# A change to a kernel

A Trainium2 kernel in raw Bass. Each change is traced through the code before it is run; then its result is given, and at the end why.

## The inputs

From the reference program:

~~~python
D_MODEL = 1024
BATCH = 1
SEQ = 256
DEPTH = 1
CHUNK = 64
Q_BLOCK = 128
DSA_HEADS = 8
DSA_HEAD_DIM = D_MODEL // DSA_HEADS
IDX_HEADS = 8
IDX_DIM = 64
IDX_TOPK_MAX = 256
GLA_HEADS = 4
GLA_DK = D_MODEL // 2 // GLA_HEADS
GLA_DV = D_MODEL // GLA_HEADS
GATE_RANK = 16
GATE_TAU = 16.0
N_EXPERTS = 32
TOP_K = 4
D_FF = D_MODEL
SWIGLU_LIMIT = 7.0
SWIGLU_ALPHA = 1.702
EXPERT_BLOCK = 128
EPS = 1e-6
IN_SIZES = (DSA_HEADS * DSA_HEAD_DIM, DSA_HEADS * DSA_HEAD_DIM, DSA_HEADS * DSA_HEAD_DIM,
            IDX_HEADS * IDX_DIM, IDX_DIM, IDX_HEADS,
            GLA_HEADS * GLA_DK, GLA_HEADS * GLA_DK, GLA_HEADS * GLA_DV, GLA_HEADS * GLA_DV,
            GATE_RANK, D_MODEL, D_MODEL)
IN_WIDTH = sum(IN_SIZES)
kernel_name = 'hybrid_dsa_gla_moe_adaln_block'
_drawn_inputs = setup_inputs
def setup_inputs(seed: int = 0) -> dict:
    key = jax.random.key(seed)
    ks = jax.random.split(key, 24)
    D = D_MODEL
    def nrm(k, shape, scale):
        return jax.random.normal(k, shape, jnp.float32) * scale
    return {
        'x': nrm(ks[0], (BATCH, SEQ, D), 1.0),
        'c': nrm(ks[1], (BATCH, D), 1.0),
        'w_ada': nrm(ks[2], (DEPTH, D, 6 * D), D ** -0.5),
        'b_ada': nrm(ks[3], (DEPTH, 6 * D), 0.02),
        'norm1_g': 1.0 + nrm(ks[4], (DEPTH, D), 0.02),
        'w_in': nrm(ks[5], (DEPTH, D, IN_WIDTH), D ** -0.5),
        'w_gate_lr': nrm(ks[6], (DEPTH, GATE_RANK, GLA_HEADS * GLA_DK), GATE_RANK ** -0.5),
        'b_gate': nrm(ks[7], (DEPTH, GLA_HEADS * GLA_DK), 0.1),
        'gla_norm_g': 1.0 + nrm(ks[8], (DEPTH, GLA_DV), 0.02),
        'w_branch_a': nrm(ks[9], (DEPTH, DSA_HEADS * DSA_HEAD_DIM, D), (DSA_HEADS * DSA_HEAD_DIM) ** -0.5),
        'w_branch_b': nrm(ks[10], (DEPTH, GLA_HEADS * GLA_DV, D), (GLA_HEADS * GLA_DV) ** -0.5),
        'w_out': nrm(ks[11], (DEPTH, D, D), D ** -0.5),
        'norm2_g': 1.0 + nrm(ks[12], (DEPTH, D), 0.02),
        'router_w': nrm(ks[13], (DEPTH, D, N_EXPERTS), D ** -0.5),
        'router_b': nrm(ks[14], (DEPTH, N_EXPERTS), 0.01),
        'w_gate_up': nrm(ks[15], (DEPTH, N_EXPERTS, D, 2 * D_FF), D ** -0.5),
        'b_gate_up': nrm(ks[16], (DEPTH, N_EXPERTS, 2 * D_FF), 0.02),
        'w_down': nrm(ks[17], (DEPTH, N_EXPERTS, D_FF, D), D_FF ** -0.5),
        'b_down': nrm(ks[18], (DEPTH, N_EXPERTS, D), 0.02),
        'final_g': 1.0 + nrm(ks[19], (D,), 0.02),
    }
def setup_inputs(seed=0):
    import zlib
    import numpy as np
    out = dict(_drawn_inputs(seed))
    spreads = {}
    factors = {'gla_norm_g': 3.889,
     'b_gate_up': 6.732,
     'b_down': 8.0,
     'final_g': 7.897,
     'router_b': 3.764}
    for name, (base, spread) in spreads.items():
        noise = np.random.default_rng([zlib.crc32(name.encode()), seed]).standard_normal(out[name].shape)
        drawn = base * np.exp(spread * noise) if base else spread * noise
        out[name] = __import__('jax').numpy.asarray(drawn.astype(out[name].dtype))
    for name, factor in factors.items():
        out[name] = (out[name] * factor).astype(out[name].dtype)
    return out
~~~

## The kernel

This version passes the check below. Parts that the changes do not touch are left out, as marked.

~~~python
from contextlib import ExitStack
import concourse.bass as bass
from concourse import mybir
F32 = mybir.dt.float32
I32 = mybir.dt.int32
ALU = mybir.AluOpType
ACT = mybir.ActivationFunctionType
AX = mybir.AxisListType
ds = bass.ds
P = 128
CHUNK = 64
EPS = 1e-6
IDX_DIM = 64
GATE_TAU = 16.0
TOP_K = 4
LIMIT = 7.0
ALPHA = 1.702
# ... lines 18 to 24 stand in the diff
    + [("small", "A"), ("wi", "A"), ("qi0", "A"), ("qi1", "A"), ("z0", "A"), ("z1", "A"), ("qa0", "A"), ("qa1", "A")]
    + [("sx0", "A"), ("sx1", "A")] + [(f"sy{i}", "A") for i in range(4)] + [("qa2", "A"), ("qa3", "A")]
    + [("qb0", "V"), ("qb1", "V"), ("kb0", "V"), ("kb1", "V"), ("ka0", "A"), ("ka1", "A")]
    + [("kdT0", "A"), ("kdT1", "A"), ("AT", "A"), ("ka2", "A"), ("ka3", "A")]
    + [(f"vb{i}", "A") for i in range(4)] + [("s1a", "V"), ("s1b", "V"), ("va0", "A"), ("va1", "A")]
    + [("s2a", "V"), ("s2b", "V"), ("va2", "A"), ("va3", "A"), ("s3a", "V"), ("s3b", "V")]
    + [("lg0", "V"), ("lg1", "V"), ("gb0", "V"), ("gb1", "V"), ("pt0", "A"), ("pt1", "A"), ("lg2", "V"), ("lg3", "V")]
    + [("ya0", "A"), ("ya1", "A"), ("lg4", "V"), ("lg5", "V"), ("gb2", "V"), ("gb3", "V")]
    + [(f"pt{i}", "A") for i in range(2, 6)] + [(f"o{i}", "V") for i in range(4)] + [("ya2", "A"), ("ya3", "A")]
# ... lines 34 to 40 stand in the diff
TAKEN = [t for t in PLAN[:10] if t[0][:2] != "xT"] + [t for t in PLAN[:10] if t[0][:2] == "xT"] + PLAN[10:]
OUT_COUNT = {name: 1 + sum(1 for _, w in TAKEN[:n] if w == who) for n, (name, who) in enumerate(TAKEN)}
PIECES = (
    [("ada", i, f"ada{i}") for i in range(4)]
    + [("qi", 0, "qi1"), ("qa", 0, "qa1"), ("qa", 1, "qa3"), ("qb", 0, "qb1"), ("kb", 0, "kb1"), ("ka", 0, "ka1"),
# ... lines 46 to 51 left out
def hybrid_block(nc, x, c, w_ada, b_ada, norm1_g, w_in, w_gate_lr, b_gate, gla_norm_g, w_branch_a, w_branch_b, w_out,
                 norm2_g, router_w, router_b, w_gate_up, b_gate_up, w_down, b_down, final_g, out):
    _, T, D = x.shape
    TT, KT = T // P, D // P
    H = D // P
    IH = 8
    GH = 4
    DV = D // GH
    NCH = T // CHUNK
    RANK = w_gate_lr.shape[1]
    E = w_gate_up.shape[1]
    NA = w_ada.shape[2] // 512
    MAXB = E + T * TOP_K // SLOTS
    NP2 = 4
    assert TT == 2 and KT == 8 and D // GH // 2 == P and w_gate_lr.shape[2] == GH * P and E == 32
    sizes = dict(qa=D, ka=D, va=D, qi=IH * IDX_DIM, ki=IDX_DIM, wi=IH, qb=GH * P, kb=GH * P, vb=D, gb=D, lr=RANK, ga=D, gm=D)
# ... lines 68 to 76 left out
    with ExitStack() as ctx:
        KB = 1024
        base = 16512
        def sb(name, at_kb, shape, dt=F32):
            return nc.alloc_sbuf_tensor_at(name, shape, dt, offset=base + int(at_kb * KB))
        def sem(name):
            return ctx.enter_context(nc.semaphore(name))
# ... lines 84 to 90 stand in the diff
        ke = sb("ke", 80, [P, GH, T])
        kd = sb("kd", 84, [P, GH, T])
        kdt = sb("kdt", 88, [P, TT, GH * P])
        S = [None, sb("S1", 72, [P, GH * DV]), sb("S2", 84, [P, GH * DV]), sb("S3", 92, [P, GH * DV])]
        z = sb("z", 84, [P, GH * T])
# ... lines 96 to 100 left out
        xs = sb("xs", 104, [P, TT, D])
        hT = sb("hT", 112, [P, KT, T])
        h2 = sb("h2", 112, [P, TT, D])
        modp = [sb(f"modp{i}", 120 + 2 * i, [P, 512]) for i in range(4)]
        qaT = sb("qaT", 120, [P, H, T])
        gaT = sb("gaT", 120, [P, KT, T])
        junk = sb("junk", 120, [P, D])
        kaT = sb("kaT", 128, [P, H, T])
        gmT = sb("gmT", 128, [P, KT, T])
        va = sb("va", 136, [P, TT, D])
        mergedT = sb("mergedT", 136, [P, KT, T])
        yb = sb("yb", 144, [P, TT, D])
        xn = sb("xn", 152, [P, TT, D])
# ... lines 114 to 116 left out
        ybT = sb("ybT", 160, [P, KT, T])
        h2T = sb("h2T", 160, [P, KT, T])
        wgl = sb("wgl", 160, [RANK, GH * P])
        wsm = sb("wsm", 162, [P, KT, IDX_DIM + IH + RANK])
# ... lines 121 to 123 left out
        gt1 = sb("gt1", 168, [P, D])
        sc2g = sb("sc2g", 172, [P, D])
        sh2 = sb("sh2", 176, [P, D])
        gt2 = sb("gt2", 180, [P, D])
# ... lines 128 to 133 left out
        fgb = sb("fgb", 190, [P, D])
        ident = sb("ident", 194, [P, P])
        ones = sb("ones", 194.5, [P, P])
        inv32 = sb("inv32", 195, [P, P])
        stack = sb("stack", 197.0, [P, 32])
        before = sb("before", 195.5, [P, P])
# ... lines 140 to 146 stand in the diff
        m_at = [203.0]
        def small(name, shape, dt=F32):
            n = 1
            for s in shape[1:]:
                n *= s
            t = sb(name, m_at[0], shape, dt)
            m_at[0] += (n * 4 + 31) // 32 * 32 / KB
            assert base + m_at[0] * KB <= 229368
            return t
        ccol = small("ccol", [P, KT])
        csig = small("csig", [P, KT])
        g1 = small("g1", [P, KT])
        gain1 = small("gain1", [P, KT])
        shift1 = small("shift1", [P, KT])
        wis = small("wis", [P, TT, IH])
        bg = small("bg", [P, GH])
        gsum = small("gsum", [P, GH, NCH])
        decay = small("decay", [P, GH, NCH])
        top8 = [small(f"top8_{i}", [P, 8]) for i in range(2)]
        mx = small("mx", [P, 24])
        nmx = small("nmx", [P, 24])
        esum = small("esum", [P, 24])
        erec = small("erec", [P, 24])
        sq = small("sq", [P, 8])
        sqe = small("sqe", [P, 8])
        root = small("root", [P, 8])
        rs = small("rs", [P, 8])
        rt_a = small("rt_a", [P, 8])
        rt_b = small("rt_b", [P, 8])
# ... lines 176 to 181 left out
        wts = sb("wts", 154, [P, TT, E])
        slot_id = sb("slot_id", 154.25, [P, TT, E])
# ... lines 184 to 189 left out
        steps8 = sb("steps8", 156, [P, T // SLOTS])
        over = sb("over", 156.25, [P, E, T // SLOTS])
        rpart = sb("rpart", 158, [P, T])
        eof = small("eof", [1, MAXB + 1])
        need_w = small("need_w", [1, MAXB + 1])
        table_e = small("table_e", [1, MAXB + 1], I32)
        table_w = small("table_w", [1, MAXB + 1], I32)
        table_used = small("table_used", [1, E], I32)
        table_n = small("table_n", [1, 1], I32)
# ... lines 199 to 221 stand in the diff
        piece_in = [sem(f"piece_in{i}") for i in range(NP2)]
        x_in, c_in, g1_in, bada_in, wsm_in, wgl_in, misc_in, late_in = (
            sem(n) for n in ("x_in", "c_in", "g1_in", "bada_in", "wsm_in", "wgl_in", "misc_in", "late_in"))
        g2_in, fg_in = sem("g2_in"), sem("fg_in")
        pool_step, dve_step, act_step = sem("pool_step"), sem("dve_step"), sem("act_step")
        consts_ready, pick_ready = sem("consts_ready"), sem("pick_ready")
        gain1_ready = sem("gain1_ready")
        csig_ready, silc_ready, xss_ready, xvar_ready, xroot_ready, xn_ready = (
            sem(n) for n in ("csig_ready", "silc_ready", "xss_ready", "xvar_ready", "xroot_ready", "xn_ready"))
        softp_ready, gsum_ready, gexp_ready, gdiff_ready, gdec_ready, kd_ready = (
            sem(n) for n in ("softp_ready", "gsum_ready", "gexp_ready", "gdiff_ready", "gdec_ready", "kd_ready"))
        rel_used, at_masked, s_ready = sem("rel_used"), sem("at_masked"), sem("s_ready")
        nmx_ready, exp_ready, prob_ready, gsig_ready = sem("nmx_ready"), sem("exp_ready"), sem("prob_ready"), sem("gsig_ready")
        oss_ready, ovar_ready, oroot_ready, yb_ready = (sem(n) for n in ("oss_ready", "ovar_ready", "oroot_ready", "yb_ready"))
        merged_ready, x2_ready, x2ss_ready, x2var_ready, x2root_ready, h2_ready = (
            sem(n) for n in ("merged_ready", "x2_ready", "x2ss_ready", "x2var_ready", "x2root_ready", "h2_ready"))
        eofc_ready = sem("eofc_ready")
        rneg_ready, rexp_ready, chosen_ready, wts_ready, tables_ready = (
# ... lines 240 to 251 stand in the diff
            sem(n) for n in ("actT_full", "actT_out", "y_full", "y_out", "sc_full", "acc_out"))
        numbers_ready = sem("numbers_ready")
        iota_ready, add_done = sem("iota_ready"), sem("add_done")
        fss_ready, fvar_ready, froot_ready, fin_ready, stored = (
            sem(n) for n in ("fss_ready", "fvar_ready", "froot_ready", "fin_ready", "stored"))
        def tile(name):
            return bank[NUMBER[name] % 8]
        def wait_tile(eng, name):
            eng.wait_ge(tile_full, NUMBER[name] + 1)
        def wait_out(eng, name):
            eng.wait_ge(out_act if TAKER[name] == "A" else out_dve, OUT_COUNT[name])
        class Steps:
            def __init__(self, eng, own):
                self.eng, self.own, self.count, self.last = eng, own, {}, None
            def __call__(self, ins, signal=None):
                signal = signal or self.own
                ins.then_inc(signal, 1)
                self.count[signal.name] = self.count.get(signal.name, 0) + 1
                self.last = (signal, self.count[signal.name])
# ... lines 271 to 274 left out
        def _(sp):
            def load_expert_piece(e, j):
                if j < 8:
                    sp.dma_start(gu_slot[j][:], w_gate_up[0, e, j * P:(j + 1) * P, :] if isinstance(e, int) else
                                 w_gate_up[0, ds(e, 1), j * P:(j + 1) * P, :].rearrange("a p n -> p (a n)")).then_inc(gu_in[j], 16)
                elif j < 12:
                    i = j - 8
                    rows = slice(2 * i * P, 2 * (i + 1) * P)
                    sp.dma_start(dn_slot[i][:], w_down[0, e, rows, :].rearrange("(i p) n -> p i n", p=P) if isinstance(e, int) else
# ... lines 284 to 291 stand in the diff
                sp.dma_start(piece[n % NP2][:], piece_source(kind, i)).then_inc(piece_in[n % NP2], 16)
                if n == PIECE_NO["ada", 9]:
                    wait_tile(sp, "o3")
                    for j in (12, 8, 9, 10, 11):
                        load_expert_piece(0, j)
            for j in range(8):
                user = [last for n, (_, _, last) in enumerate(PIECES) if n % NP2 == j // 2][-1]
                wait_tile(sp, user)
                load_expert_piece(0, j)
            sp.wait_ge(tables_ready, 1)
            with sp.Fori(1, E) as e:
# ... lines 303 to 311 stand in the diff
            sp.wait_ge(fin_ready, TT)
            sp.dma_start(out[0].rearrange("(t p) n -> p t n", p=P), final[:]).then_inc(stored, 16)
            sp.wait_ge(stored, 16)
        @block.gpsimd
        def _(pool):
            step = Steps(pool, pool_step)
            step(nc.gpsimd.memset(ident[:], 0.0))
            step(nc.gpsimd.memset(ones[:], 1.0))
# ... lines 320 to 322 left out
            step(nc.gpsimd.iota(iota[:], [[1, SLOTS]], base=0, channel_multiplier=0, allow_small_or_imprecise_dtypes=True))
            step.settle()
            step(nc.gpsimd.affine_select(out=ident[:], in_=ident[:], compare_op=ALU.not_equal, fill=1.0, base=0,
# ... lines 326 to 334 left out
            step(nc.gpsimd.affine_select(out=before[:], in_=ones[:], compare_op=ALU.is_gt, fill=0.0, base=0,
# ... lines 336 to 339 left out
            wait_out(pool, "AT")
            for half in range(2):
                v = AT[64 * half:64 * half + 64, :].rearrange("p (c i) -> p c i", i=CHUNK)
                step(nc.gpsimd.affine_select(out=v, in_=v, compare_op=ALU.is_ge, fill=0.0, base=0,
# ... lines 344 to 349 stand in the diff
            step(nc.gpsimd.iota(number[:], [[0, 1]], base=0, channel_multiplier=1,
                                allow_small_or_imprecise_dtypes=True), numbers_ready)
        @block.scalar
        def _(act):
# ... lines 354 to 363 left out
            act.dma_start(gng[:], gla_norm_g[0:1, :].to_broadcast([P, DV])).then_inc(late_in, 16)
            act.dma_start(wr[:], router_w[0].rearrange("(k p) n -> p k n", p=P)).then_inc(late_in, 16)
            act.dma_start(rb[:], router_b[0:1, :]).then_inc(late_in, 16)
            act.dma_start(fgb[:], final_g.rearrange("(a n) -> a n", a=1).to_broadcast([P, D])).then_inc(fg_in, 16)
            def take(name, *ops):
                wait_tile(act, name)
                for n, (o, i, f, kw) in enumerate(ops):
                    ins = A(o, i, f, **kw)
                    if n == len(ops) - 1:
                        step(ins, out_act)
                    else:
                        step(ins)
# ... lines 376 to 382 left out
            for i in range(4):
                take(f"ada{i}", (modp[i][:], tile(f"ada{i}")[:], ACT.Copy, {}))
            act.wait_ge(gain1_ready, 1)
            for i in (1, 3):
                t, half = divmod(i, 2)
                take(f"xT{i}", *[(hT[:, k, t * P:(t + 1) * P], tile(f"xT{i}")[:, (k % 4) * P:(k % 4 + 1) * P], ACT.Identity,
                                  dict(scale=gain1[:, k:k + 1], bias=shift1[:, k:k + 1])) for k in range(4 * half, 4 * half + 4)])
            take("small", (kiT[:], tile("small")[:, 0:T], ACT.Copy, {}),
                 (lrT[:], tile("small")[0:RANK, T:2 * T], ACT.Copy, {}))
            take("wi", (wis[:].rearrange("p t h -> p (t h)"), tile("wi")[:, 0:TT * IH], ACT.Copy, dict(scale=float(IH) ** -0.5)))
            for i in range(2):
                take(f"qi{i}", (qiT[:, 2 * i:2 * i + 2, :].rearrange("p a b -> p (a b)"), tile(f"qi{i}")[:], ACT.Copy,
                                dict(scale=IDX_DIM ** -0.5)))
            act.wait_ge(misc_in, 16)
            for i in range(2):
                take(f"z{i}", *[(z[:, (2 * i + j) * T:(2 * i + j + 1) * T], tile(f"z{i}")[:, j * T:(j + 1) * T], ACT.Identity,
# ... lines 399 to 451 left out
            def take_ya(i):
                t, half = divmod(i, 2)
# ... lines 454 to 481 left out
            def take_sig(dst, kind, i):
                take(f"{kind}{i}", (dst[:, 2 * i:2 * i + 2, :].rearrange("p a b -> p (a b)"), tile(f"{kind}{i}")[:], ACT.Sigmoid, {}))
            def take_T(dst, kind, i):
                t, half = divmod(i, 2)
                take(f"{kind}{i}", (dst[:, 4 * half:4 * half + 4, t * P:(t + 1) * P],
                                    tile(f"{kind}{i}")[:].rearrange("p (h q) -> p h q", h=4), ACT.Copy, {}))
# ... lines 488 to 493 left out
            for r in range(8):
                if r >= 2:
                    wait_tile(act, f"ab{r - 2}")
                take(f"ap{r}", (modq[r % 2][:], tile(f"ap{r}")[:], ACT.Copy, {}))
            step(A(warm[:, 0:1], ident[:, 0:1], ACT.Sqrt))
            for i in range(4):
                cc, t = divmod(i, TT)
# ... lines 501 to 506 left out
            step(A(warm[:, 1:2], ident[:, 0:1], ACT.Exp))
            for i in range(4):
                take_T(h2T, "hh", i)
            take("rp", (rpart[:], tile("rp")[:, 0:T], ACT.Copy, {}))
# ... lines 511 to 537 stand in the diff
                step.settle()
            act.wait_ge(fvar_ready, 1)
            step(A(root[:, 0:TT], sqe[:, 0:TT], ACT.Sqrt), froot_ready)
        @block.vector
        def _(dve):
            V = nc.vector
            step = Steps(dve, dve_step)
            def chain(ins, signal=None):
                step(ins, signal)
                step.settle()
            def inverse_root(n, count, seen, var_ready, root_ready):
                dve.wait_ge(*seen)
                chain(V.tensor_scalar(sqe[:, 0:n], sq[:, 0:n], 1.0 / count, EPS, ALU.mult, ALU.add), var_ready)
# ... lines 551 to 554 left out
                chain(V.tensor_scalar(rt_b[:, 0:n], rt_b[:, 0:n], -0.5, 1.5, ALU.mult, ALU.add))
# ... lines 556 to 558 left out
            step(V.tensor_copy(silc[:], csig[:].unsqueeze(2).to_broadcast([P, KT, 32])), silc_ready)
            inverse_root(TT, D, (xss_ready, TT), xvar_ready, xroot_ready)
# ... lines 561 to 563 left out
            step(V.tensor_copy(shift1[:], tile("colA")[:, 0:KT]))
            dve.wait_ge(g1_in, 16)
            step(V.scalar_tensor_tensor(gain1[:, 0:4], tile("colA")[:, KT:KT + 4], 1.0, g1[:, 0:4], ALU.add, ALU.mult), out_dve)
            wait_tile(dve, "colB")
            chain(V.scalar_tensor_tensor(gain1[:, 4:8], tile("colB")[:, 0:4], 1.0, g1[:, 4:8], ALU.add, ALU.mult), out_dve)
            step(V.memset(primer[:, 0:1], 0.0), gain1_ready)
            for i in (0, 2):
                t, half = divmod(i, 2)
                wait_tile(dve, f"xT{i}")
                for j in range(4):
                    k = 4 * half + j
                    step(V.tensor_scalar(hT[:, k, t * P:(t + 1) * P], tile(f"xT{i}")[:, j * P:(j + 1) * P],
                                         gain1[:, k:k + 1], shift1[:, k:k + 1], ALU.mult, ALU.add), out_dve if j == 3 else None)
# ... lines 577 to 579 left out
            chain(V.tensor_tensor_scan(G[:], reset[:], z[:], 0.0, ALU.mult, ALU.add))
            Gc = G[:].rearrange("p (c i) -> p c i", i=CHUNK)
            chain(V.tensor_copy(gsum[:].rearrange("p h n -> p (h n)").unsqueeze(2), Gc[:, :, CHUNK - 1:CHUNK]), gsum_ready)
            step(V.tensor_tensor(softp[:].rearrange("p (c i) -> p c i", i=CHUNK),
                                 gsum[:].rearrange("p h n -> p (h n)").unsqueeze(2).to_broadcast([P, GH * NCH, CHUNK]), Gc,
# ... lines 585 to 604 left out
            for t in range(TT):
                src = score[t]
                for r in range(CHUNK // 8):
                    dst = work[t][r % 2]
# ... lines 609 to 624 left out
            def state(n):
                for half, name in enumerate((f"s{n}a", f"s{n}b")):
                    wait_tile(dve, name)
                    for j in range(2):
                        h = 2 * half + j
                        src = tile(name)[:, j * DV:(j + 1) * DV]
                        dst = S[n][:, h * DV:(h + 1) * DV]
                        signal = out_dve if j == 1 else None
# ... lines 633 to 661 left out
            def gate(i):
                cc, t = divmod(i, TT)
                dst = yb[:, t, 512 * cc:512 * cc + 512]
                dve.wait_ge(gsig_ready, i + 1)
                chain(V.tensor_tensor(dst, tile(f"gb{i}")[:], dst, ALU.mult), out_dve)
                dst = dst.rearrange("p (h v) -> p h v", h=2)
# ... lines 668 to 686 left out
            for i in range(4):
                t, half = divmod(i, 2)
                for j in range(2):
                    h = 2 * half + j
                    dst = yb[:, t, h * DV:(h + 1) * DV]
                    step(V.scalar_tensor_tensor(dst, tile(f"o{i}")[:, j * DV:(j + 1) * DV], rs[:, 2 * i + j:2 * i + j + 1], dst,
                                                ALU.mult, ALU.mult), out_dve if j == 1 else None)
            for r in range(8):
                dst = (gt1, sh2, sc2g, gt2)[r // 2][:, 512 * (r % 2):512 * (r % 2) + 512]
# ... lines 696 to 713 left out
            for i in range(4):
# ... lines 715 to 717 left out
                chain(V.tensor_tensor(tmp[:], tile(f"wo{i}")[:], gt1[:, 512 * cc:512 * cc + 512], ALU.mult), out_dve)
                chain(V.tensor_tensor(xv, xv, tmp[:], ALU.add), x2_ready)
            dve.wait_ge(x2ss_ready, 4)
            chain(V.tensor_tensor(sq[:, 0:TT], sq[:, 0:TT], sq[:, TT:2 * TT], ALU.add))
            inverse_root(TT, D, (x2ss_ready, 4), x2var_ready, x2root_ready)
            for t in range(TT):
                for half in range(2):
                    cols_ = slice(512 * half, 512 * half + 512)
                    chain(V.scalar_tensor_tensor(h2[:, t, cols_], xs[:, t, cols_], rs[:, t:t + 1], sc2g[:, cols_],
                                                 ALU.mult, ALU.mult))
                    step(V.tensor_tensor(h2[:, t, cols_], h2[:, t, cols_], sh2[:, cols_], ALU.add), h2_ready)
            step(V.memset(lg[:, :, E:E + TOP_K], PAD))
            wait_tile(dve, "rl")
            chain(V.tensor_copy(lg[:, :, 0:E], tile("rl")[:, 0:TT * E].rearrange("p (t e) -> p t e", e=E)), out_dve)
            for t in range(TT):
# ... lines 733 to 736 left out
                step(V.tensor_scalar(chosen[:, t, :], lgw[:, t, 0:E], GONE, None, ALU.is_equal), chosen_ready)
            for t in range(TT):
                dve.wait_ge(rexp_ready, t + 1)
                step.settle()
                chain(V.scalar_tensor_tensor(wts[:, t, :], eexp[:, t, :], 1.0, chosen[:, t, :], ALU.mult, ALU.mult,
                                             accum_out=rt_a[:, t:t + 1]))
                chain(V.reciprocal(rt_b[:, t:t + 1], rt_a[:, t:t + 1]))
                chain(V.tensor_scalar(wts[:, t, :], wts[:, t, :], rt_b[:, t:t + 1], None, ALU.mult), wts_ready)
            wait_tile(dve, "rt")
            counts = tile("rt")[:, TT * E:TT * E + E]
            dve.wait_ge(numbers_ready, 1)
            chain(V.tensor_tensor(over[:], counts.unsqueeze(2).to_broadcast([P, E, T // SLOTS]),
                                  steps8[:].unsqueeze(1).to_broadcast([P, E, T // SLOTS]), ALU.is_gt))
            chain(V.tensor_reduce(blocks[:], over[:], AX.X, ALU.add))
            chain(V.tensor_tensor_scan(cum[:], ones[:, 0:E], blocks[:], 0.0, ALU.mult, ALU.add))
            chain(V.tensor_scalar(le[:], cum[0:MAXB + 1, :], number[0:MAXB + 1, :], None, ALU.is_le))
            chain(V.tensor_reduce(eofc[:], le[:], AX.X, ALU.add), eofc_ready)
            chain(V.tensor_tensor(cumx[:], cum[:], blocks[:], ALU.subtract))
            for t in range(TT):
                chain(V.scalar_tensor_tensor(slot_id[:, t, :], cumx[:], float(SLOTS), tile("rt")[:, t * E:(t + 1) * E],
                                             ALU.mult, ALU.add), out_dve if t == 1 else None)
                chain(V.scalar_tensor_tensor(slot_id[:, t, :], slot_id[:, t, :], 1.0, chosen[:, t, :], ALU.add, ALU.mult))
                chain(V.tensor_scalar(slot_id[:, t, :], slot_id[:, t, :], -1.0, None, ALU.add))
            wait_tile(dve, "te")
            chain(V.tensor_scalar(eof[:], tile("te")[0:1, 0:MAXB + 1], float(E - 1), None, ALU.min), out_dve)
            step(V.tensor_copy(table_e[:], eof[:]))
            step(V.tensor_scalar(need_w[:], eof[:], 16.0, 16.0, ALU.mult, ALU.add))
            chain(V.tensor_scalar(usedf[:], cumx[0:1, :], 1.0, None, ALU.add))
# ... lines 765 to 801 stand in the diff
                chain(V.tensor_tensor(acc[:, t, :], acc[:, t, :], gt2[:], ALU.mult))
                chain(V.tensor_tensor(xs[:, t, :], xs[:, t, :], acc[:, t, :], ALU.add), add_done if t == 1 else None)
            inverse_root(TT, D, (fss_ready, TT), fvar_ready, froot_ready)
            dve.wait_ge(fg_in, 16)
# ... lines 806 to 810 left out
        def _(pe):
            M = nc.tensor.matmul
            filled = [0]
            def begin(name):
                assert PLAN[filled[0]][0] == name, (PLAN[filled[0]][0], name)
                if filled[0] >= 8:
                    wait_out(pe, PLAN[filled[0] - 8][0])
                filled[0] += 1
                return tile(name)
            def full(ins):
                ins.then_inc(tile_full, 1)
# ... lines 822 to 825 left out
            def modulation_part(name, a):
                w = arrived("ada", a)
                ps = begin(name)
                M(ps[0:32, :], pick[0:NA, a, :], bada[0:NA, :], start=True, stop=False)
                for r in range(2):
                    for q in range(4):
                        k = 4 * r + q
                        ins = M(ps[32 * q:32 * q + 32, :], silc[:, k, :], w[:, k, :], start=(r == 0 and q > 0), stop=(r == 1),
                                tile_position=(0, 32 * q))
                full(ins)
            def by_feature(kind, c, src):
                w = arrived(kind, c)
                for j in range(2):
                    ps = begin(f"{kind}{2 * c + j}")
                    for f in range(2):
                        for k in range(KT):
                            a = (2 * j + f) * P
                            ins = M(ps[:, f * T:(f + 1) * T], w[:, k, a:a + P], src[:, k, :], start=(k == 0), stop=(k == KT - 1))
                    full(ins)
            def by_token(kind, c, src):
                w = arrived(kind, c)
                for t in range(TT):
                    ps = begin(f"{kind}{2 * c + t}")
                    for k in range(KT):
                        ins = M(ps[:], src[:, k, t * P:(t + 1) * P], w[:, k, :], start=(k == 0), stop=(k == KT - 1))
# ... lines 851 to 867 left out
            for i in range(4):
                t, half = divmod(i, 2)
# ... lines 870 to 896 left out
            wait_out(pe, "small")
# ... lines 898 to 974 left out
            def attend(i):
                ps = begin(f"ya{i}")
                t, half = divmod(i, 2)
# ... lines 978 to 983 left out
                else:
                    wait_out(pe, f"pt{3 + 2 * half}")
# ... lines 986 to 1010 left out
            for i in range(4):
                t, half = divmod(i, 2)
# ... lines 1013 to 1022 left out
                full(ins)
# ... lines 1024 to 1027 left out
            for i in range(4):
                t, half = divmod(i, 2)
                wait_out(pe, f"o{2 * t + 1}")
                transposes(f"yT{i}", yb, t, half)
            for cc in range(2):
                by_feature("gm", cc, hT)
            for r in range(8):
                modulation_part(f"ap{r}", 4 + r)
                ps = begin(f"ab{r}")
                wait_out(pe, f"ap{r}")
                full(M(ps[:], inv32[:], modq[r % 2][:], start=True, stop=True))
# ... lines 1039 to 1045 left out
            for i in range(4):
                t, half = divmod(i, 2)
                pe.wait_ge(h2_ready, i + 1)
                transposes(f"hh{i}", h2, t, half)
            ps = begin("rp")
            wait_out(pe, "hh3")
            pe.wait_ge(late_in, 48)
            for r in range(2):
                for q in range(4):
                    k = 4 * r + q
                    ins = M(ps[32 * q:32 * q + 32, 0:T], wr[:, k, :], h2T[:, k, :], start=(r == 0), stop=(r == 1))
            full(ins)
            ps = begin("rl")
            wait_out(pe, "rp")
            for t in range(TT):
                M(ps[:, t * E:(t + 1) * E], rpart[:, t * P:(t + 1) * P], stack[:], start=True, stop=False)
                ins = M(ps[:, t * E:(t + 1) * E], ones[0:1, :], rb[:], start=False, stop=True)
            full(ins)
            ps = begin("rt")
            pe.wait_ge(chosen_ready, TT)
            M(ps[:, 0:E], before[:], chosen[:, 0, :], start=True, stop=True)
            M(ps[:, E:2 * E], ones[:], chosen[:, 0, :], start=True, stop=False)
            M(ps[:, E:2 * E], before[:], chosen[:, 1, :], start=False, stop=True)
            M(ps[:, 2 * E:3 * E], ones[:], chosen[:, 0, :], start=True, stop=False)
            full(M(ps[:, 2 * E:3 * E], ones[:], chosen[:, 1, :], start=False, stop=True))
# ... lines 1071 to 1095 stand in the diff
            nb = pe.value_load(table_n[0:1, 0:1], min_val=1, max_val=MAXB)
            with pe.Fori(0, nb) as g:
                g1_ = pe.snap(g + 1)
                g2_ = pe.snap(g + 2)
                landed = pe.value_load(table_w[0:1, ds(g, 1)], min_val=16, max_val=16 * E)
                pe.wait_ge(bgu_in, landed)
# ... lines 1102 to 1148 stand in the diff
_INS = ['x', 'c', 'w_ada', 'b_ada', 'norm1_g', 'w_in', 'w_gate_lr', 'b_gate', 'gla_norm_g', 'w_branch_a', 'w_branch_b',
        'w_out', 'norm2_g', 'router_w', 'router_b', 'w_gate_up', 'b_gate_up', 'w_down', 'b_down', 'final_g']
def kernel(**inputs):
    import numpy as np
# ... lines 1153 to 1164 left out
~~~

## The check

Each version is built for the chip and then run in the instruction-level simulator with its race detector on. The run must end, and the outputs must be finite and agree with the reference within bounds. A version can fail by a data race, a semaphore race, a deadlock, NaN or inf, wrong values, a read of memory that it has not written, or a refusal by the build. The simulator fills memory that was never written with NaN and refuses most reads of bytes that still belong to an earlier tile.

## Change 1, to the kernel above

~~~diff
--- before.py
+++ after.py
@@ -18,7 +18,7 @@
 HIDDEN = -1.0e30
 GONE = -3.0e38
 PAD = -2.0e38
-SLOTS = 32
+SLOTS = 64
 PLAN = (
     [("ada0", "A"), ("ada1", "A"), ("xT0", "V"), ("xT1", "A"), ("xT2", "V"), ("xT3", "A"), ("ada2", "A")]
     + [("colA", "V"), ("ada3", "A"), ("colB", "V")]
@@ -34,7 +34,8 @@
     + [(f"ga{i}", "A") for i in range(4)] + [(f"yT{i}", "A") for i in range(4)] + [(f"gm{i}", "A") for i in range(4)]
     + [t for r in range(8) for t in ((f"ap{r}", "A"), (f"ab{r}", "V"))]
     + [(f"wa{i}", "V") for i in range(4)] + [(f"wb{i}", "V") for i in range(4)] + [(f"wo{i}", "V") for i in range(4)]
-    + [(f"hh{i}", "A") for i in range(4)] + [("rp", "A"), ("rl", "V"), ("rt", "V"), ("te", "V")]
+    + [(f"hh{i}", "A") for i in range(4)] + [("rp", "A"), ("rl", "V"), ("rt", "V"), ("te", "V"), ("wt", "A")]
+    + [(f"bs{i}", "V") for i in range(4)]
 )
 NUMBER = {name: n for n, (name, _) in enumerate(PLAN)}
 TAKER = dict(PLAN)
@@ -84,7 +85,7 @@
         piece = [sb(f"piece{i}", 16 * i, [P, KT, 512]) for i in range(NP2)]
         gu_slot = [sb(f"gu_slot{j}", 8 * j, [P, 2048]) for j in range(8)]
         dn_slot = [sb(f"dn_slot{j}", 64 + 8 * j, [P, 2, D]) for j in range(4)]
-        bias_row = sb("bias_row", 96, [33, 2 * D])
+        bias_row = sb("bias_row", 96, [1, 2 * D])
         vb = sb("vb", 64, [P, TT, D])
         G = sb("G", 72, [P, GH * T])
         qe = sb("qe", 76, [P, GH, T])
@@ -140,7 +141,6 @@
         silc = sb("silc", 196, [P, KT, 32])
         pick = sb("pick", 197.125, [NA, NA, 32])
         bada = sb("bada", 198.625, [NA, 512])
-        iota = sb("iota", 200.625, [P, SLOTS])
         gng = sb("gng", 200.75, [P, DV])
         wr = sb("wr", 201.75, [P, KT, E])
         rb = sb("rb", 202.75, [1, E])
@@ -199,23 +199,26 @@
         number = small("number", [P, 1])
         primer = small("primer", [P, 14])
         usedf = small("usedf", [1, E])
+        iota = small("iota", [P, SLOTS])
         warm = small("warm", [P, 2])
         acc = sb("acc", 120, [P, TT, D])
-        xg = sb("xg", 128, [P, 2, P])
-        gx = sb("gx", 129, [P, 256])
-        gcl = sb("gcl", 130, [P, 256])
-        sig = sb("sig", 132, [P, 256])
-        ucl = sb("ucl", 134, [P, 256])
-        act_t = sb("act_t", 136, [P, 256])
-        actT = sb("actT", 138, [P, 2, P])
-        ysb = sb("ysb", 140, [P, 256])
-        sel = sb("sel", 142, [P, TT, SLOTS])
-        selw = sb("selw", 143, [P, TT, 4, SLOTS])
-        selwT = sb("selwT", 144, [P, T])
+        xg = sb("xg", 128, [P, 4, P])
+        gx = sb("gx", 130, [P, 512])
+        gcl = sb("gcl", 132, [P, 512])
+        sig = sb("sig", 134, [P, 512])
+        ucl = sb("ucl", 136, [P, 512])
+        act_t = sb("act_t", 138, [P, 512])
+        actT = sb("actT", 140, [P, 4, P])
+        ysb = sb("ysb", 142, [P, 512])
+        sel = sb("sel", 144, [P, TT, SLOTS])
+        selw = sb("selw", 144.5, [P, TT, 2, SLOTS])
+        selwT = sb("selwT", 145.5, [P, T])
+        wT = sb("wT", 147, [E, T])
+        bd = sb("bd", 148, [E, D])
         final = sb("final", 0, [P, TT, D])
         junk2 = sb("junk2", 160, [P, D])
         bank = [ctx.enter_context(nc.psum_tensor(f"bank{i}", [P, 512], F32)) for i in range(8)]
-        sum_bank = [bank[6], bank[7], bank[4], bank[5]]
+        sum_bank = [[bank[6], bank[7]], [bank[4], bank[5]]]
         tile_full = sem("tile_full")
         out_act = sem("out_act")
         out_dve = sem("out_dve")
@@ -240,12 +243,13 @@
             sem(n) for n in ("rneg_ready", "rexp_ready", "chosen_ready", "wts_ready", "tables_ready"))
         gu_in = [sem(f"gu_in{j}") for j in range(8)]
         dn_in = [sem(f"dn_in{j}") for j in range(4)]
-        bgu_in, bdn_in = sem("bgu_in"), sem("bdn_in")
+        bgu_in, bd_in = sem("bgu_in"), sem("bd_in")
         gu_used = [sem(f"gu_used{j}") for j in range(8)]
         dn_used = [sem(f"dn_used{j}") for j in range(4)]
         bias_used = sem("bias_used")
-        sel_ready, gath_full, gx_out, gxT_full, xg_out, selw_out = (
-            sem(n) for n in ("sel_ready", "gath_full", "gx_out", "gxT_full", "xg_out", "selw_out"))
+        sel_ready, gath_full, gx_out, gxT_full, xg_out = (
+            sem(n) for n in ("sel_ready", "gath_full", "gx_out", "gxT_full", "xg_out"))
+        selw_ready, selwT_full, selw_out = sem("selw_ready"), sem("selwT_full"), sem("selw_out")
         gu_full, gcl_ready, ucl_ready, sig_ready, gs_ready, act_ready = (
             sem(n) for n in ("gu_full", "gcl_ready", "ucl_ready", "sig_ready", "gs_ready", "act_ready"))
         actT_full, actT_out, y_full, y_out, sc_full, acc_out = (
@@ -284,8 +288,7 @@
                                  w_down[0, ds(e, 1), rows, :].rearrange("a (i p) n -> p (a i) n", p=P)).then_inc(dn_in[i], 16)
                 else:
                     one = slice(e, e + 1) if isinstance(e, int) else ds(e, 1)
-                    sp.dma_start(bias_row[0:1, :], b_gate_up[0, one, :]).then_inc(bgu_in, 16)
-                    sp.dma_start(bias_row[32:33, 0:D], b_down[0, one, :]).then_inc(bdn_in, 16)
+                    sp.dma_start(bias_row[:], b_gate_up[0, one, :]).then_inc(bgu_in, 16)
             for n, (kind, i, last) in enumerate(PIECES):
                 if n >= NP2:
                     wait_tile(sp, PIECES[n - NP2][2])
@@ -303,9 +306,7 @@
                 free = sp.value_load(table_used[0:1, ds(e, 1)], min_val=1, max_val=MAXB + 1)
                 for j in (12, 0, 1, 2, 3, 4, 5, 6, 7, 8, 9, 10, 11):
                     here, used = ((gu_in[j], gu_used[j]) if j < 8 else (dn_in[j - 8], dn_used[j - 8]) if j < 12 else
-                                  (bdn_in, bias_used))
-                    if j == 12:
-                        sp.wait_ge(bgu_in, 16 * e)
+                                  (bgu_in, bias_used))
                     sp.wait_ge(here, 16 * e)
                     sp.wait_ge(used, free)
                     load_expert_piece(e, j)
@@ -344,6 +345,8 @@
                                              pattern=[[0, 2 * GH], [1, CHUNK]], channel_multiplier=-1), at_masked)
             wait_tile(pool, "ya3")
             pool.dma_start(sc2g[:], norm2_g[0:1, :].to_broadcast([P, D])).then_inc(g2_in, 16)
+            wait_tile(pool, "yT3")
+            pool.dma_start(bd[:], b_down[0]).then_inc(bd_in, 16)
             wait_tile(pool, "wa3")
             step(nc.gpsimd.iota(steps8[:], [[SLOTS, T // SLOTS]], base=0, channel_multiplier=0,
                                 allow_small_or_imprecise_dtypes=True))
@@ -511,27 +514,29 @@
             act.wait_ge(rneg_ready, 1)
             for t in range(TT):
                 step(A(eexp[:, t, :], lg[:, t, 0:E], ACT.Exp, bias=nr8[:, t:t + 1]), rexp_ready)
+            take("wt", (wT[:], tile("wt")[0:E, 0:T], ACT.Copy, {}))
             act.wait_ge(gath_full, 1)
-            step(A(gx[:], bank[2][:, 0:256], ACT.Copy), gx_out)
+            step(A(gx[:], bank[2][:], ACT.Copy), gx_out)
             act.wait_ge(gxT_full, 1)
-            step(A(xg[:].rearrange("p j s -> p (j s)"), bank[2][:, 256:512], ACT.Copy), xg_out)
+            step(A(xg[:].rearrange("p j s -> p (j s)"), bank[3][:], ACT.Copy), xg_out)
             act.wait_ge(tables_ready, 1)
             nb = act.value_load(table_n[0:1, 0:1], min_val=1, max_val=MAXB)
             with act.Fori(0, nb) as g:
                 g1_ = act.snap(g + 1)
                 g2_ = act.snap(g + 2)
-                act.wait_ge(acc_out, g1_)
-                A(selwT[:], bank[3][:, 0:T], ACT.Copy).then_inc(selw_out, 1)
                 act.wait_ge(gcl_ready, g1_)
                 A(sig[:], gcl[:], ACT.Sigmoid, scale=ALPHA).then_inc(sig_ready, 1)
                 act.wait_ge(gath_full, g2_)
-                A(gx[:], bank[2][:, 0:256], ACT.Copy).then_inc(gx_out, 1)
+                A(gx[:], bank[2][:], ACT.Copy).then_inc(gx_out, 1)
                 act.wait_ge(actT_full, g1_)
-                A(actT[:].rearrange("p c s -> p (c s)"), bank[4][:, 0:256], ACT.Copy).then_inc(actT_out, 1)
+                A(actT[:].rearrange("p c s -> p (c s)"), bank[4][:], ACT.Copy).then_inc(actT_out, 1)
+                act.wait_ge(selwT_full, g1_)
+                act.wait_ge(acc_out, g1_)
+                A(selwT[:], bank[1][:, 0:T], ACT.Copy).then_inc(selw_out, 1)
                 act.wait_ge(gxT_full, g2_)
-                A(xg[:].rearrange("p j s -> p (j s)"), bank[2][:, 256:512], ACT.Copy).then_inc(xg_out, 1)
+                A(xg[:].rearrange("p j s -> p (j s)"), bank[3][:], ACT.Copy).then_inc(xg_out, 1)
                 act.wait_ge(y_full, g1_)
-                A(ysb[:], bank[5][:, 0:256], ACT.Copy).then_inc(y_out, 1)
+                A(ysb[:], bank[5][:], ACT.Copy).then_inc(y_out, 1)
             act.wait_ge(add_done, 1)
             for t in range(TT):
                 step(A(junk2[:], xs[:, t, :], ACT.Square, accum_out=sq[:, t:t + 1]), fss_ready)
@@ -765,37 +770,48 @@
             step(V.tensor_copy(table_w[:], need_w[:]))
             step(V.tensor_copy(table_used[:], usedf[:]))
             chain(V.tensor_copy(table_n[:], cum[0:1, E - 1:E]), tables_ready)
-            def select(e, signal):
+            def select(e):
                 for t in range(TT):
-                    V.tensor_scalar(sel[:, t, :], iota[:], slot_id[:, t, ds(e, 1)], None, ALU.is_equal)
+                    ins = V.tensor_scalar(sel[:, t, :], iota[:], slot_id[:, t, ds(e, 1)], None, ALU.is_equal)
+                ins.then_inc(sel_ready, 1)
+            def select_weights(e):
                 for t in range(TT):
-                    ins = V.tensor_scalar(selw[:, t, :, :], iota[:].unsqueeze(1).to_broadcast([P, 4, SLOTS]),
+                    ins = V.tensor_scalar(selw[:, t, :, :], iota[:].unsqueeze(1).to_broadcast([P, 2, SLOTS]),
                                           slot_id[:, t, ds(e, 1)], wts[:, t, ds(e, 1)], ALU.is_equal, ALU.mult)
-                ins.then_inc(signal, 1)
+                ins.then_inc(selw_ready, 1)
             e0 = dve.value_load(table_e[0:1, 0:1], min_val=0, max_val=E - 1)
-            select(e0, sel_ready)
+            select(e0)
+            select_weights(e0)
             for n, s_ in enumerate(gu_used + dn_used + [bias_used]):
                 step(V.memset(primer[:, n:n + 1], 0.0), s_)
-            step(V.memset(acc[:], 0.0), acc_out)
+            for i in range(4):
+                t, half = divmod(i, 2)
+                wait_tile(dve, f"bs{i}")
+                step(V.tensor_copy(acc[:, t, 512 * half:512 * half + 512], tile(f"bs{i}")[:]), out_dve)
+            step(V.memset(primer[:, 13:14], 0.0), acc_out)
             nb = dve.value_load(table_n[0:1, 0:1], min_val=1, max_val=MAXB)
             with dve.Fori(0, nb) as g:
                 g1_ = dve.snap(g + 1)
                 e = dve.value_load(table_e[0:1, ds(g + 1, 1)], min_val=0, max_val=E - 1)
-                dve.wait_ge(gxT_full, g1_)
+                dve.wait_ge(gath_full, g1_)
+                dve.wait_ge(selw_ready, g1_)
                 V.tensor_scalar(iota[:], iota[:], float(SLOTS), None, ALU.add).then_inc(iota_ready, 1)
                 dve.wait_ge(iota_ready, g1_)
-                select(e, sel_ready)
+                select(e)
                 dve.wait_ge(gu_full, g1_)
-                V.tensor_scalar(gcl[:], bank[0][:, 0:256], LIMIT, None, ALU.min).then_inc(gcl_ready, 1)
-                V.tensor_scalar(ucl[:], bank[0][:, 256:512], LIMIT, -LIMIT, ALU.min, ALU.max).then_inc(ucl_ready, 1)
+                V.tensor_scalar(gcl[:], bank[0][:], LIMIT, None, ALU.min).then_inc(gcl_ready, 1)
+                V.tensor_scalar(ucl[:], bank[1][:], LIMIT, -LIMIT, ALU.min, ALU.max).then_inc(ucl_ready, 1)
                 dve.wait_ge(sig_ready, g1_)
                 V.tensor_tensor(gcl[:], gcl[:], sig[:], ALU.mult).then_inc(gs_ready, 1)
                 dve.wait_ge(gs_ready, g1_)
                 V.scalar_tensor_tensor(act_t[:], ucl[:], 1.0, gcl[:], ALU.add, ALU.mult).then_inc(act_ready, 1)
+                dve.wait_ge(selwT_full, g1_)
+                select_weights(e)
                 dve.wait_ge(sc_full, g1_)
-                for q in range(4):
-                    dst = acc[:, :, 256 * q:256 * q + 256]
-                    ins = V.tensor_tensor(dst, dst, sum_bank[q][:].rearrange("p (t n) -> p t n", t=TT), ALU.add)
+                for t in range(TT):
+                    for q in range(2):
+                        dst = acc[:, t, 512 * q:512 * q + 512]
+                        ins = V.tensor_tensor(dst, dst, sum_bank[t][q][:], ALU.add)
                 ins.then_inc(acc_out, 1)
             dve.wait_ge(acc_out, dve.snap(nb + 1))
             for t in range(TT):
@@ -1071,25 +1087,31 @@
             ps = begin("te")
             pe.wait_ge(eofc_ready, 1)
             full(M(ps[0:1, 0:MAXB + 1], eofc[:], ident[0:MAXB + 1, 0:MAXB + 1], start=True, stop=True))
+            ps = begin("wt")
+            pe.wait_ge(wts_ready, TT)
+            for t in range(TT):
+                ins = nc.tensor.transpose(ps[0:E, t * P:(t + 1) * P], wts[:, t, :], ident[:])
+            full(ins)
+            pe.wait_ge(bd_in, 16)
+            wait_out(pe, "wt")
+            for i in range(4):
+                t, half = divmod(i, 2)
+                full(M(begin(f"bs{i}")[:], wT[:, t * P:(t + 1) * P], bd[:, 512 * half:512 * half + 512], start=True, stop=True))
             def gather(also=None):
                 for t in range(TT):
-                    for q in range(4):
-                        ins = M(bank[2][32 * q:32 * q + 32, 0:256], sel[:, t, :], h2[:, t, 256 * q:256 * q + 256],
+                    for q in range(2):
+                        ins = M(bank[2][64 * q:64 * q + 64, :], sel[:, t, :], h2[:, t, 512 * q:512 * q + 512],
                                 start=(t == 0), stop=(t == TT - 1))
                         if also is not None and t == 0 and q == 0:
                             ins.then_inc(also, 1)
                 ins.then_inc(gath_full, 1)
-            def gather_weights():
-                for t in range(TT):
-                    nc.tensor.transpose(bank[3][:, t * P:(t + 1) * P], selw[:, t, :, :].rearrange("p a s -> p (a s)"), ident[:])
             def gather_transposes():
-                for j in range(2):
-                    ins = nc.tensor.transpose(bank[2][:, 256 + j * P:256 + (j + 1) * P], gx[:, j * P:(j + 1) * P], ident[:])
+                for j in range(4):
+                    ins = nc.tensor.transpose(bank[3][:, j * P:(j + 1) * P], gx[:, j * P:(j + 1) * P], ident[:])
                 ins.then_inc(gxT_full, 1)
-            wait_out(pe, "rt")
+            wait_out(pe, "te")
             pe.wait_ge(sel_ready, 1)
             gather()
-            gather_weights()
             pe.wait_ge(gx_out, 1)
             gather_transposes()
             pe.wait_ge(tables_ready, 1)
@@ -1102,47 +1124,47 @@
                 pe.wait_ge(xg_out, g1_)
                 for k in range(KT):
                     pe.wait_ge(gu_in[k], landed)
-                    for q in range(4):
-                        ins = M(bank[0][32 * q:32 * q + 32, :], xg[:, k % 2, 32 * (k // 2):32 * (k // 2) + 32],
-                                gu_slot[k][:].rearrange("p (u n) -> p u n", u=2)[:, :, 256 * q:256 * q + 256],
-                                start=(k == 0), stop=(k == KT - 1))
+                    for u in range(2):
+                        for q in range(2):
+                            cols_ = slice(1024 * u + 512 * q, 1024 * u + 512 * q + 512)
+                            ins = M(bank[u][64 * q:64 * q + 64, :], xg[:, k % 4, 64 * (k // 4):64 * (k // 4) + 64],
+                                    gu_slot[k][:, cols_], start=(k == 0), stop=(k == KT - 1))
                     ins.then_inc(gu_used[k] if k < KT - 1 else gu_full, 1)
                     if k == 0:
-                        for q in range(4):
-                            M(bank[0][32 * q:32 * q + 32, :], ones[0:1, 0:SLOTS],
-                              bias_row[0:1, :].rearrange("p (u n) -> p u n", u=2)[:, :, 256 * q:256 * q + 256],
-                              start=False, stop=False)
+                        for u in range(2):
+                            for q in range(2):
+                                cols_ = slice(1024 * u + 512 * q, 1024 * u + 512 * q + 512)
+                                ins = M(bank[u][64 * q:64 * q + 64, :], ones[0:1, 0:SLOTS], bias_row[0:1, cols_],
+                                        start=False, stop=False)
+                        ins.then_inc(bias_used, 1)
                 pe.wait_ge(sel_ready, g2_)
                 gather(gu_used[KT - 1])
-                pe.wait_ge(selw_out, g1_)
-                gather_weights()
                 pe.wait_ge(acc_out, g1_)
                 pe.wait_ge(act_ready, g1_)
-                for j in range(2):
+                for j in range(4):
                     ins = nc.tensor.transpose(bank[4][:, j * P:(j + 1) * P], act_t[:, j * P:(j + 1) * P], ident[:])
                 ins.then_inc(actT_full, 1)
+                pe.wait_ge(selw_ready, g1_)
+                for t in range(TT):
+                    ins = nc.tensor.transpose(bank[1][:, t * P:(t + 1) * P], selw[:, t, :, :].rearrange("p a s -> p (a s)"), ident[:])
+                ins.then_inc(selwT_full, 1)
                 pe.wait_ge(gx_out, g2_)
                 gather_transposes()
-                pe.wait_ge(bdn_in, landed)
                 pe.wait_ge(actT_out, g1_)
                 for f in range(KT):
                     if f % 2 == 0:
                         pe.wait_ge(dn_in[f // 2], landed)
-                    for q in range(4):
-                        ins = M(bank[5][32 * q:32 * q + 32, 0:256], actT[:, f % 2, 32 * (f // 2):32 * (f // 2) + 32],
-                                dn_slot[f // 2][:, f % 2, 256 * q:256 * q + 256], start=(f == 0), stop=(f == KT - 1))
-                    if f == 0:
-                        for q in range(4):
-                            ins = M(bank[5][32 * q:32 * q + 32, 0:256], ones[32:33, 0:SLOTS],
-                                    bias_row[32:33, 256 * q:256 * q + 256], start=False, stop=False)
-                        ins.then_inc(bias_used, 1)
+                    for q in range(2):
+                        ins = M(bank[5][64 * q:64 * q + 64, :], actT[:, f % 4, 64 * (f // 4):64 * (f // 4) + 64],
+                                dn_slot[f // 2][:, f % 2, 512 * q:512 * q + 512], start=(f == 0), stop=(f == KT - 1))
                     if f % 2 == 1:
                         ins.then_inc(dn_used[f // 2] if f < KT - 1 else y_full, 1)
+                pe.wait_ge(selw_out, g1_)
                 pe.wait_ge(y_out, g1_)
                 for t in range(TT):
-                    for q in range(4):
-                        ins = M(sum_bank[q][:, 256 * t:256 * t + 256], selwT[32 * q:32 * q + 32, t * P:(t + 1) * P],
-                                ysb[32 * q:32 * q + 32, :], start=True, stop=True)
+                    for q in range(2):
+                        ins = M(sum_bank[t][q][:], selwT[64 * q:64 * q + 64, t * P:(t + 1) * P], ysb[64 * q:64 * q + 64, :],
+                                start=True, stop=True)
                         if t == 0 and q == 0:
                             ins.then_inc(dn_used[3], 1)
                 ins.then_inc(sc_full, 1)
~~~

### Trace

1. Hunks in diff order.
 - `SLOTS` 32 to 64, so `MAXB` becomes 32 + 1024/64 = 48.
 - `PLAN` gains `wt` (A) and `bs0..3` (V).
 - `bias_row` [33,2D] to [1,2D]. `iota` moves from 200.625 into the `small` area.
 - The loop buffers from 128 KB up are widened; `wT` is at 147 and `bd` at 148. `sum_bank` becomes [[6,7],[4,5]].
 - Semaphores: `bdn_in` goes; `bd_in`, `selw_ready`, `selwT_full` come.
 - SP loads only the gate/up bias per expert. Pool loads all of `b_down` into `bd`.
 - ACT takes `wt`, reads banks 2, 3, 1, 4, 5. DVE splits `select`, seeds `acc` from `bs*`, reads banks 0 and 1.
 - PE makes `wt`/`bs*`, works in two 64-partition halves, transposes `selw` into bank 1.

2. Space. 128 `xg` (2 KB), 130 `gx`, 132 `gcl`, 134 `sig`, 136 `ucl`, 138 `act_t`, 140 `actT`, 142 `ysb` to 144. `sel` is 2·64·4 = 512 B to 144.5; `selw` 2·2·64·4 = 1024 B to 145.5; `selwT` 1 KB to 146.5; `wT` 147 to 148; `bd` 148 to 152. `wts` starts at 154. No two loop buffers overlap. In the `small` area `eof`, `need_w`, `table_e`, `table_w` each go from 65·4 rounded to 288 B down to 49·4 rounded to 224 B. That frees 256 B, exactly what `iota` (64·4) takes, so the assert on 229368 is unaffected.

3. Older owners of 144 to 152: `yb`. Does the `bd` DMA overwrite `yb[:,1,:]` while it is read? Its last printed readers are `transposes(f"yT{i}", yb, t, half)`, and Pool does `wait_tile(pool, "yT3")` first; the last transpose carries `tile_full`, and the Trainium skill's TensorE page says matmuls complete in program order. `wT`, `sel`, `selw`, `selwT` are written later still. Some allocations (lines 96-100, 114-116, 121-123, 128-133) are left out, so no overlap with them can be claimed. The 128 to 144 buffers lie over `gmT`, finished before `wo3`, and `mergedT`, last read by `wo3`'s own matmuls.

4. Banks of the new tiles. Counting `PLAN`: 10, 18, 26, 32, 37, 45, 51, 59, 65, 75, 87, 103, 115. So `hh0..3` are 115-118, `rp` 119 (bank 7), `rl` 120 (0), `rt` 121 (1), `te` 122 (2), `wt` 123 (3), `bs0..3` 124-127 (4, 5, 6, 7). `begin` waits for the tile eight earlier: `bs0` for `hh1`, `bs3` for `rp`. The taker order is A: `hh*`, `rp`, `wt`; V: `rl`, `rt`, `te`, `bs*`, the same as the code order on ACT and DVE, so `OUT_COUNT` fits.

5. Entry to banks in the prologue. `gather()` writes bank 2, after `wait_out(pe, "te")`, which also covers `rl` and `rt` in banks 0 and 1 as earlier `out_dve` counts. `gather_transposes()` writes bank 3, after `wait_out(pe, "wt")`. Banks 4-7 hold `bs*`; the first loop write there follows `pe.wait_ge(acc_out, g1_)` with value 1, raised by the primer memset behind the four copies in the DVE FIFO. The first in-loop read of `acc` waits for `sc_full`, which itself follows that `acc_out`, so the same-engine read-after-write has a semaphore chain.

6. Bias of the down projection. `wT` is [32,256], from transposes of `wts[:, t, :]` after `wts_ready` 2; `bd` is awaited with `bd_in` 16 and `wT` with `wait_out(pe, "wt")`. K = 32, M = 128, N = 512 fills one bank. The result is sum over e of wts·b_down, which is what the old slot-wise bias summed to, since unchosen weights are multiplied by 0. It enters before the `gt2` product, as before.

7. Index algebra. `gather` puts feature 512q+c of slot s at partition 64q+s. The transpose gives `xg[p, j, 64q+s]` = feature 512q+128j+p, so k = 4q+j; the code reads `xg[:, k % 4, 64 * (k // 4):...]`. For k = 0: j 0, q 0; k = 5: j 1, q 1; k = 7: j 3, q 1. It agrees. `actT` and f use the same form, with `dn_slot[f // 2][:, f % 2]` being rows 128f. Gate columns go to bank 0 and up columns to bank 1. The scatter pairs `selwT[64q..]` with `ysb[64q..]` and lands features 512q in `sum_bank[t][q]`; the DVE adds the same slice.

8. Written bits. In banks 0 and 1 each half does its own `start` at k = 0. The skill's PSUM page says such a matmul clears its bank over the quadrants written; 64 partitions are two whole quadrants, so the halves do not disturb each other. The bias follows with `start=False` onto set bits. Output starts 0 and 64 are legal column positions. Could the scatter's two row tiles (rows 0-63, 64-127) meet in one bank? q picks the bank: 6 or 7, then 4 or 5; each bank gets one write.

9. Bank 1 serves both `ucl` and `selwT`. In trip g PE overwrites it after `act_ready` g+1, which follows the `ucl` read. ACT copies it after `selwT_full` g+1, and PE waits `selw_out` g+1 before scatter, hence before the next trip's gate/up writes. `selwT` itself is rewritten after `acc_out` g+1, that is after scatter g-1. Closed for g = 0, a middle g and the last.

10. `sel`, `selw`, `iota`. Trip 0: DVE waits `gath_full` 1 and `selw_ready` 1, raises `iota` to 64..127, writes `sel` for block 1. `selw` for block 1 is written only after `selwT_full` 1, when block 0's transposes have read it. PE takes `selw` for block g at `selw_ready` g+1, and DVE cannot run ahead of `selwT_full` g+1. Last trip: index g+1 is at most 48 in a 49-entry table.

11. Buffers between ACT and PE. Bank 2 is rewritten after `gx_out` g+1, bank 3 after `xg_out` g+1; `gx` is rewritten after `gxT_full` g+1, `xg` after `gxT_full` g+2, which sits behind the gate/up reads on PE. `ysb` and `actT` are rewritten behind PE's earlier reads of them. The y copy leaves bank 5 before scatter by `y_out`, and `actT_out` clears bank 4.

12. Deadlock? PE order: gate/up, gather, act transposes, `selwT_full`, gxT, down, scatter. ACT order: sig, gx, actT, selwT, xg, ysb. DVE order: sel, gcl/ucl, act, selw, adds. Each wait points to something already issued earlier in that order; `acc_out` g+1 comes from trip g-1. Pool's extra wait for `yT3` precedes `wa3`, which PE reaches later.

13. Slot counters. `bias_used` is primed by 1 and rises once per block on the last bias matmul; SP needs cumx[e]+1. `bgu_in` waits 16e before the next load, so loads do not share a count in flight, and PE waits `landed`. `gu_used[7]` and `dn_used[3]` rise on later PE matmuls as before. Primer columns 0..12 and 13 fit [P,14].

14. Every followed suspicion closes. The riskiest new access is the `selw` transpose into bank 1, between the `ucl` read and the next gate/up write; `pe.wait_ge(act_ready, g1_)` and `pe.wait_ge(selw_out, g1_)` close it. The remaining doubt is the left-out allocations near 148 KB. The forecast is a pass.

Verdict before the run: it passes the check (chance of passing: 88 in 100).

### Result

The version passed the check.

## Why change 1 passed

A near version failed with a data race:

~~~text
RaceCondition: Single-core race (core 0)
WRITE(gng_139) without proper synchronization with prior op WRITE(iota_138) which is Pool instruction #11, but this WRITE is only synchronized with Pool instructions through #4. The current op is SDMA packets on HWDGE queue of Activation (qActDynamicHW) engines 0,1,2,3,4,5,6,7,8,9,10,11,12,13,14,15 (#8 on engine 0).
Prior Instruction I-421 :  PL Iota out=[dt.float32@iota_138_set:[[64, 128], [1, 64]]] pattern=[[1, 64]] base=0 channel_multiplier=0  update:S[pool_step]++1
[cut]
~~~

From that version to this one:

~~~diff
--- before.py
+++ after.py
@@ -142,5 +142,4 @@
         pick = sb("pick", 197.125, [NA, NA, 32])
         bada = sb("bada", 198.625, [NA, 512])
-        iota = sb("iota", 200.625, [P, SLOTS])
         gng = sb("gng", 200.75, [P, DV])
         wr = sb("wr", 201.75, [P, KT, E])
@@ -201,4 +200,5 @@
         primer = small("primer", [P, 14])
         usedf = small("usedf", [1, E])
+        iota = small("iota", [P, SLOTS])
         warm = small("warm", [P, 2])
         acc = sb("acc", 120, [P, TT, D])
~~~

The easiest place to break is the width of `iota`, declared `[P, SLOTS]`. At `SLOTS = 32` it takes 128 bytes per partition, so `sb("iota", 200.625, ...)` ended at 200.75 KB, exactly where `gng` starts. At `SLOTS = 64` it takes 256 bytes and would end at 200.875 KB, 128 bytes inside `gng`. The passing version deletes that fixed allocation and declares `iota = small("iota", [P, SLOTS])`, where `m_at` moves on by the tensor's real size and an assert bounds the end.

The near version kept the fixed address. Its message names exactly this pair: the write of `gng_139` by a DMA on the Activation queue, against the Pool `Iota` writing `iota_138` (I-421, Pool instruction #11), while the DMA was synchronized with Pool only through #4. Nothing orders those two writes, and with separate bytes nothing has to. The deciding rule, that overlapping writes need a synchronization, comes from the message; the overlap comes from the code's offsets.

The move costs no net space in the printed `small` tensors. `MAXB` falls from 64 to 48, so `eof`, `need_w`, `table_e` and `table_w` each shrink from 288 to 224 bytes, 256 in all, which is what `iota` adds.

The loop's bank and semaphore handoffs also hold in the simulator. That pass settles nothing about the chip.

The trace in hindsight. The forecast was right. Step 2 came nearest to the deciding point: it recounted the 256 bytes freed and the 256 that `iota` needs. It did not say why `iota` had to leave 200.625, where its doubled size would run 128 bytes into `gng`, so the risk shown by the near run was closed only in effect. Step 14 named the `selw` transpose into bank 1 as riskiest; its two waits do close it.

Step 3's "finished before wo3" for `gmT` rested on left-out lines, and its doubt about unseen allocations near 148 KB stayed open. The pass settles the reuse of both areas for the simulator: it reported no race or foreign read there.

To carry over. When a constant that sizes tensors is raised, recompute the end of every tensor placed at a fixed offset with that constant in its shape, small ones included, against its neighbour's start. Writers on different engines that needed no ordering while their bytes were separate will race once the bytes overlap, if nothing orders them.
